# A change to a kernel

A Trainium2 kernel in Tile. Each change is traced through the code before it is run; then its result is given, and at the end why.

## The inputs

From the reference program:

~~~python
D_MODEL = 1024
BATCH = 1
SEQ = 256
DEPTH = 2
N_MEM = 256
RMS_EPS = 1e-6
MAX_POS_OFFSET = 1024
MASK_VALUE = -1e30
SSM_GROUPS = 32
SSM_GROUP_CH = 16
SSM_WIDTH = SSM_GROUPS * SSM_GROUP_CH
SSM_STATE = 64
MLA_HEADS = 8
MLA_Q_RANK = 512
MLA_KV_RANK = 256
MLA_NOPE = 64
MLA_ROPE = 32
MLA_V = 64
MLA_WIDTH = MLA_HEADS * MLA_V
ROPE_THETA = 10000.0
Q_BLOCK = 128
HG_HEADS = 4
HG_DK = 128
HG_DV = 128
HG_WIDTH = HG_HEADS * HG_DK
HG_CHUNK = 64
X_HEADS = 4
X_HEAD_DIM = 128
X_WIDTH = X_HEADS * X_HEAD_DIM
D_FF = -(-(8 * D_MODEL) // (3 * 256)) * 256
N_BRANCH = 3
IN_SPLITS = [SSM_WIDTH, MLA_Q_RANK, MLA_KV_RANK, MLA_ROPE,
             HG_HEADS * HG_DK, HG_HEADS * HG_DK, HG_HEADS * HG_DV, HG_HEADS * HG_DV,
             N_BRANCH * D_MODEL]
D_IN = sum(IN_SPLITS)
HEAD_DIM = 64
A_HEADS = 8
A_KV = 1
A_WINDOW = 128
A_QBLOCK = 128
B_HEADS = 8
B_KV = 2
CMP_LEN = 32
CMP_STRIDE = 16
CMP_HIDDEN = 256
SLC_LEN = 64
SLC_TOPN = 8
WIN_LEN = 512
B_QBLOCK = 128
C_HEADS = 16
def setup_inputs(seed=0):
    out = dict(first_inputs(seed))
    for name, value in second_inputs(seed + 1).items():
        if name != "x":
            out[name + "_2"] = value
    return out
def setup_inputs(seed=0):
    import zlib
    import numpy as np
    out = dict(_drawn_inputs(seed))
    spreads = {}
    factors = {'ssm_lam_re': 64.0,
     'ssm_lam_im': 3.712,
     'ssm_b_re': 5.275,
     'ssm_b_im': 5.169,
     'ssm_c_re': 5.256,
     'ssm_c_im': 5.194,
     'ssm_log_step': 3.943,
     'mla_q_norm': 8.0,
     'mla_kv_norm': 4.61,
     'norm_cross': 7.441,
     'norm_mem': 4.862,
     'b_ada_2': 8.0,
     'norm_g_2': 8.0,
     'a_sinks_2': 22.211,
     'cmp_pe_k_2': 8.0,
     'cmp_w1_k_2': 5.437,
     'cmp_w2_k_2': 5.116,
     'cmp_pe_v_2': 8.0,
     'final_g_2': 7.38}
    for name, (base, spread) in spreads.items():
        noise = np.random.default_rng([zlib.crc32(name.encode()), seed]).standard_normal(out[name].shape)
        drawn = base * np.exp(spread * noise) if base else spread * noise
        out[name] = __import__('jax').numpy.asarray(drawn.astype(out[name].dtype))
    for name, factor in factors.items():
        out[name] = (out[name] * factor).astype(out[name].dtype)
    return out
~~~

## The kernel

This version passes the check below. Parts that the changes do not touch are left out, as marked.

~~~python
import math
from contextlib import ExitStack
import numpy as np
import concourse.bass as bass
import concourse.tile as tile
from concourse import mybir
F32 = mybir.dt.float32
F32R = mybir.dt.float32r
BF16 = mybir.dt.bfloat16
I32 = mybir.dt.int32
AF = mybir.ActivationFunctionType
ALU = mybir.AluOpType
AX = mybir.AxisListType
PSUM = bass.MemoryType.PSUM
P = 128
NT = 2
D = 1024
EPS = 1e-6
NEG = -1e30
# ... lines 20 to 44 left out
    masks = np.concatenate([np.where(i[None, :] > i[:, None], NEG, 0.0), np.where(i[None, :] <= i[:, None], NEG, 0.0),
                            cm.reshape(P, -1)], 1).astype(np.float32)
# ... lines 47 to 81 left out
    tm = np.zeros((P, 9, P), np.float32)
# ... lines 83 to 109 left out
    main, _, tm, lm, masks = constants()
# ... lines 111 to 115 left out
        u, ql, kv, kr, hq, hf, hi, hg, gt = [w[:, edges[i]:edges[i + 1]] for i in range(9)]
# ... lines 117 to 139 left out
        br, bi = (a[n][l].transpose(1, 0, 2) for n in ("ssm_b_re", "ssm_b_im"))
# ... lines 141 to 154 left out
    qa, ka, va, za, qb, kc, vc, ks, vs, kw, vw, gb, zb = [e[:, sz[i]:sz[i + 1]] for i in range(13)]
# ... lines 156 to 173 left out
class Net:
    def __init__(self, ctx, tc, A, dbg=None):
        self.tc, self.nc, self.A, self.dbg = tc, tc.nc, A, dbg or {}
        self.cat = constants()[1]
        mk = lambda n, b, **k: ctx.enter_context(tc.tile_pool(name=n, bufs=b, **k))
# ... lines 179 to 185 stand in the diff
    def t(self, shape, tag, dtype=F32, bufs=1, pool=None):
        self.n += 1
        return (pool or self.wk).tile(list(shape), dtype, name=f"{tag}_{self.n}", tag=tag, bufs=bufs)
    def s(self, slot, shape, dtype=F32):
        w = {"E": 2048, "G": 1024, "M": 1024, "H": 512, "B": 512, "Q": 256}[slot[0]]
        n = int(np.prod(shape[1:]))
        assert n <= w, (slot, shape)
        t = self.t([P, w], slot, dtype)[:shape[0], :n]
        if len(shape) == 2:
            return t
        names = "abcd"[:len(shape) - 1]
        return t.rearrange(f"p ({' '.join(names)}) -> p {' '.join(names)}", **dict(zip(names, shape[1:])))
    def ps(self, pool, shape, tag):
        self.n += 1
        return pool.tile(list(shape), F32, name=f"{tag}_{self.n}", tag=tag)
    def accb(self, shape=(P, 512)):
        return self.ps(self.acc, shape, "acc")
    def trb(self, shape=(P, 512)):
# ... lines 204 to 209 stand in the diff
    def dump(self, name, ap):
        if name in self.dbg:
            self.nc.gpsimd.dma_start(self.dbg[name], ap)
    def bcast(self, name, n, tag, bufs=1):
# ... lines 214 to 217 left out
        nc, A = self.nc, self.A
# ... lines 219 to 227 left out
        nc, A = self.nc, self.A
# ... lines 229 to 232 left out
        b = self.cp.tile([P, 512], BF16, name="maskb")
        nc.vector.tensor_copy(b, mraw)
        self.maskb = {"causal": b[:, :P], "swa": b[:, P:2 * P], "cmp": b[:, 2 * P:]}
    def setup_hgrn(self):
        nc, A = self.nc, self.A
        self.tm = self.cp.tile([P, 9, P], F32R, name="tm")
        tm = self.tm.rearrange("p l q -> p (l q)")
# ... lines 240 to 249 left out
    def piece(self, src, cw, nk):
        nc = self.nc
        raw = self.t([P, 512], "raw", pool=self.rawp, bufs=None)[:, :nk * cw].rearrange("p (k c) -> p k c", k=nk)
        nc.sync.dma_start(raw, src)
        hi = self.t([P, 512], "whi", F32R, pool=self.hip, bufs=None)[:, :nk * cw].rearrange("p (k c) -> p k c", k=nk)
        nc.scalar.copy(hi, raw)
        lo = self.t([P, 512], "wlo", F32R, pool=self.lop, bufs=None)[:, :nk * cw].rearrange("p (k c) -> p k c", k=nk)
        nc.vector.tensor_sub(lo, raw, hi)
        return hi, lo
    def pieces(self, name, c, kt):
        W = self.A[name]
        cw = W.shape[3]
        return [(k, min(PK, kt - k), cw, W[c][:, k:k + min(PK, kt - k), :]) for k in range(0, kt, PK)]
    def mm3(self, ps, l, r, first, last):
        nc = self.nc
        nc.tensor.matmul(ps, l[0], r[0], start=first, stop=False)
        nc.tensor.matmul(ps, l[0], r[1], start=False, stop=False)
# ... lines 267 to 284 stand in the diff
        nc = self.nc
        w = parts[0].shape[1]
        r = self.t([P, w], tag, bufs=2)
        if len(parts) > 1:
            nc.gpsimd.tensor_add(r, parts[0], parts[1])
            src = r
        else:
            src = parts[0]
        nc.gpsimd.tensor_scalar(r, src, 1.0 / n, EPS, op0=ALU.mult, op1=ALU.add)
        r2 = self.t([P, w], tag + "b", bufs=2)
        nc.gpsimd.tensor_tensor(r2, r, self.nhalf[:, :w], op=ALU.pow)
        return r2
    def ssq(self, src, tag):
        n = src.shape[1]
        s = self.t([P, 1], tag, bufs=2)
        j = self.t([P, 512], "junk", BF16)
        self.nc.scalar.activation(j[:, :n], src, AF.Square, accum_out=s)
        return s
    def transT(self, src, kt, t, tag, scale=None, slots=None):
        if slots:
            hi, lo = self.s(slots[0], [P, kt, P], F32R), self.s(slots[1], [P, kt, P], F32R)
        else:
            hi, lo = self.t([P, kt, P], f"{tag}h{t}", F32R), self.t([P, kt, P], f"{tag}l{t}", F32R)
        self.transT_into(src, kt, hi, lo, 0, scale)
        return hi, lo
    def transT_into(self, src, kt, hi, lo, k_at, scale=None):
        nc = self.nc
        for b in range(0, kt, 4):
            nb = min(4, kt - b)
            pt = self.trb([P, 4, P])[:, :nb]
            for j in range(nb):
                nc.tensor.transpose(pt[:, j, :], src[:, (b + j) * P:(b + j + 1) * P], self.ident)
            h, l = hi[:, k_at + b:k_at + b + nb, :], lo[:, k_at + b:k_at + b + nb, :]
            if scale is None:
                nc.scalar.copy(h, pt)
                nc.vector.tensor_sub(l, pt, h.bitcast(F32))
            else:
                nc.scalar.mul(h, pt, scale)
                nc.vector.scalar_tensor_tensor(l, pt, scale, h.bitcast(F32), op0=ALU.mult, op1=ALU.subtract)
# ... lines 324 to 331 left out
    def sincos(self, ang, k, s, c, sign=1.0):
# ... lines 333 to 337 left out
        nc.vector.tensor_scalar(ang, ang, PI_IN, -PI_IN, op0=ALU.min, op1=ALU.max)
# ... lines 339 to 345 stand in the diff
        order = [h for b in range(step) for h in range(b, nh, step)]
        for h0 in range(0, nh, hp):
            hs = order[h0:h0 + hp]
# ... lines 349 to 374 left out
            pts = self.t([P, hp * nkt, P], "probT", bufs=2)
            self.copy(pts, pt)
# ... lines 377 to 382 stand in the diff
        nc = self.nc
# ... lines 384 to 391 left out
        S = {"knT": [], "kp": [], "qnT": [], "V": []}
# ... lines 393 to 410 left out
    def mla_qkv(self, l, S):
        nc = self.nc
        KT = self.s("E0", [96, 8, 256])
# ... lines 414 to 418 left out
                nc.vector.tensor_copy(kf[:, :, 64:], S["kp"][t].unsqueeze(1).to_broadcast([P, 4, 32]))
# ... lines 420 to 425 left out
        QT = [self.s(f"M{t}", [96, 8, P]) for t in range(NT)]
        for i in range(2):
            pqq = self.proj(S["qnT"], f"wuq{l}", i, 4)
            for t in range(NT):
                q = self.t([P, 512], "w2a", bufs=2)[:, :384].rearrange("p (h d) -> p h d", h=4)
                src = pqq[t].rearrange("p (h d) -> p h d", h=4)
                nc.scalar.copy(q[:, :, :64], src[:, :, :64])
                tmp = self.t([P, 2, 4, 16], "qpet")
                self.rope1(None, src[:, :, 64:80], src[:, :, 80:96],
                           self.mcos[:, t, :].unsqueeze(1).to_broadcast([P, 4, 16]),
                           self.msin[:, t, :].unsqueeze(1).to_broadcast([P, 4, 16]),
# ... lines 437 to 457 stand in the diff
        r = self.t([P, 8], "rden", bufs=2)[:, :n]
        nc.vector.reciprocal(r, den[:, :n])
        nc.vector.tensor_mul(y.rearrange("p (h d) -> p h d", h=n), o, self.bc(r, o.shape[2]))
    def headsT(self, src, out, w=P, slot=None):
        n = src.shape[1] // w
        tp = self.trb([P, 4, P])[:w, :n]
        for j in range(n):
            self.nc.tensor.transpose(tp[:, j, :], src[:, j * w:(j + 1) * w], self.ident)
        self.copy(out, tp)
    def hg_f(self, l, hT):
        nc = self.nc
        lb = self.lower() if l else None
        S = {"lfh": [], "lfl": [], "kT": [], "qT": [], "V": [], "G": []}
        ps = self.proj(hT, f"win{l}", 2, 8)
# ... lines 472 to 497 left out
        for t in range(NT):
            tp = self.trb([P, 4, P])
            for j in range(4):
                nc.tensor.transpose(tp[:, j, :], aa[t][:, j * P:(j + 1) * P], self.ident)
            kT = self.s(f"H{10 + t}", [P, 4, P])
            nc.scalar.copy(kT, tp)
            S["kT"].append(kT)
# ... lines 505 to 511 stand in the diff
            nc.vector.scalar_tensor_tensor(th, th, 1.0, ps[t], op0=ALU.add, op1=ALU.mult)
            tp = self.trb([P, 4, P])
            for j in range(4):
                nc.tensor.transpose(tp[:, j, :], th[:, j * P:(j + 1) * P], self.ident)
            qT = self.s(f"H{12 + t}", [P, 4, P])
            nc.scalar.mul(qT, tp, 0.5)
# ... lines 518 to 529 stand in the diff
            nc.vector.scalar_tensor_tensor(th, th, 1.0, ps[t], op0=ALU.add, op1=ALU.mult)
# ... lines 531 to 542 stand in the diff
                    for half in range(2):
                        d = self.atb([P, 512])
                        for i, (a, b) in enumerate(((0, 4),) if half == 0 else ((4, 7), (7 + t, 8 + t))):
                            T = self.tm[:, a:b, :].rearrange("p l t -> p (l t)")
# ... lines 547 to 587 left out
    def hg_out(self, S):
        nc = self.nc
        outT = []
        for t in range(NT):
            o = self.accb([P, 4, P])
            for h in range(4):
                A = S["A"][t, h // 2]
                nc.tensor.matmul(o[:, h, :], A[0][:, h % 2, :], S["V"][t][:, h * P:(h + 1) * P], start=True, stop=t == 0)
                if t == 1:
                    nc.tensor.matmul(o[:, h, :], A[1][:, h % 2, :], S["V"][0][:, h * P:(h + 1) * P], start=False, stop=True)
# ... lines 598 to 615 left out
        nc, A = self.nc, self.A
        sg = self.cst("sgn")
        raw = self.t([P, 3, 32], "s5raw")
# ... lines 619 to 621 left out
        st, a, ph, th, w1, w2, w3, w4, hs, cre, cim, rho = (f[:, i, :] for i in range(12))
# ... lines 623 to 635 left out
        nc.scalar.activation(w1, a, AF.Tanh, scale=0.5)
# ... lines 637 to 641 left out
        cb, sb = self.t([P, 32, 16], "s5cb"), self.t([P, 32, 16], "s5sb")
        nc.vector.tensor_mul(base, self.bc(th, 16), self.cst("cidx").unsqueeze(1).to_broadcast([P, 32, 16]))
        self.sincos(flat(ang), flat(k), flat(pi), flat(pr))
        self.sincos(flat(base), flat(kb), flat(sb), flat(cb), sign=sg)
        nc.scalar.activation(hs, ph, AF.Sin, scale=0.5)
# ... lines 647 to 676 left out
    def s5_build(self, l, q, T):
# ... lines 678 to 686 left out
        X, Y, CX, CY = (bcr[:, i] for i in range(4))
# ... lines 688 to 691 left out
# ... lines 692 to 712 stand in the diff
        tmp = self.s("B9", [P, 8, 4, 16])
        nc.vector.tensor_mul(cT, m4(CX), b4(T["pr"][:, gs, 4:8]))
        nc.vector.tensor_mul(tmp, m4(CY), b4(T["pi"][:, gs, 4:8]))
# ... lines 716 to 718 left out
        lo = lambda v: v[:, gs, 0:8].unsqueeze(2).to_broadcast([P, 8, 8, 8])
        hi = lambda v: v[:, gs, 8:16].unsqueeze(3).to_broadcast([P, 8, 8, 8])
        nc.vector.tensor_mul(cs, lo(T["cb"]), hi(T["cb"]))
        nc.vector.tensor_mul(tmp, lo(T["sb"]), hi(T["sb"]))
# ... lines 723 to 725 left out
        nc.vector.tensor_mul(tmp, lo(T["sb"]), hi(T["cb"]))
# ... lines 727 to 732 left out
    def s5_apply(self, q, W, u, gT):
        nc = self.nc
        uc = W["io"].rearrange("p t g h -> p t (g h)")
# ... lines 736 to 752 stand in the diff
        nc.vector.tensor_mul(V2, V, W["cs"])
# ... lines 754 to 760 stand in the diff
        w = self.s("B8", [P, 512])
        nc.vector.tensor_mul(w, sw, W["sn"])
        V2 = self.s("B9", [P, 512])
# ... lines 764 to 776 stand in the diff
# ... lines 777 to 780 left out
        nc.scalar.activation(a, a, AF.Tanh, scale=math.sqrt(2.0 / math.pi))
        nc.vector.scalar_tensor_tensor(a, a, 1.0, y, op0=ALU.add, op1=ALU.mult)
        self.dump(f"s5g{q}", a)
        for t in range(NT):
# ... lines 785 to 791 stand in the diff
            v = self.t([P, 512], f"s5u{t}")
            self.copy(v, ps[t])
            u.append(v)
        gT = []
# ... lines 796 to 806 stand in the diff
        self.xs = [self.cp.tile([P, D], F32, name=f"x{t}") for t in range(NT)]
# ... lines 808 to 819 left out
    def lower(self):
# ... lines 821 to 836 left out
# ... lines 837 to 843 stand in the diff
            self.nc.scalar.activation(g, ps[t], AF.Tanh, scale=0.5)
            out.append(g)
        return out
    def gains(self, l):
        nc, A = self.nc, self.A
# ... lines 849 to 853 left out
    def mixer(self, l):
        nc, A = self.nc, self.A
        g = self.bcast(f"norm_mix{l}", D, "gbc")
        hT = self.normT(self.xs, g)
# ... lines 858 to 883 stand in the diff
                nc.vector.scalar_tensor_tensor(y, gt[t], 1.0, ps[t], op0=ALU.add, op1=ALU.mult)
# ... lines 885 to 891 stand in the diff
                for t in range(NT):
                    a = self.s(f"Q{2 + t}", [P, 256])
                    nc.scalar.activation(a, ps[t][:, 256:], AF.Tanh, scale=0.5)
                    nc.vector.scalar_tensor_tensor(a, a, 1.0, ps[t][:, :256], op0=ALU.add, op1=ALU.mult)
                    nc.vector.scalar_tensor_tensor(a, gt[t][:, s * 256:(s + 1) * 256], 1.0, a, op0=ALU.add, op1=ALU.mult)
                    m = mg[t][:, j * 256:(j + 1) * 256]
                    nc.vector.scalar_tensor_tensor(m, a, 0.5, m, op0=ALU.mult, op1=ALU.add)
# ... lines 899 to 905 stand in the diff
            ps = [[self.accb() for _ in range(NT)] for _ in range(2)]
            W = self.A[name]
            todo = []
            for k in range(kt):
                for c in range(2):
                    w = self.piece(W[c][:, k:k + 1, :], 512, 1)
# ... lines 912 to 921 left out
        for c in range(2):
            ps = self.proj(lhs, name, c, kt, tm=3 * c)
            for t in range(NT):
                x = self.xs[t][:, c * 512:(c + 1) * 512]
                if gate is None:
                    nc.vector.tensor_add(x, x, ps[t])
                else:
# ... lines 929 to 948 stand in the diff
            k = self.t([P, 512], "w2a", bufs=2)
# ... lines 950 to 967 stand in the diff
            q = self.t([P, 512], "w2a", bufs=2)
            self.copy(q, ps[t])
            qT = self.s(f"H{4 + t}", [P, 4, P])
            self.headsT(q, qT)
            o = self.accb([P, 4, P])
            den = self.t([P, 8], "den", bufs=2)
# ... lines 974 to 979 left out
    def ffn(self, l):
        nc = self.nc
        g = self.bcast(f"norm_ffn{l}", D, "gbc")
        hT = self.normT(self.xs, g)
        E = [self.s(f"E{t}", [P, 16, P], F32R) for t in range(NT)]
        Hs = [self.s(f"H{i}", [P, 4, P], F32R) for i in range(14)]
        def at(i, k, n):
            if k < 8:
                return E[i // 2][:, (i % 2) * 8 + k:(i % 2) * 8 + k + n, :]
# ... lines 989 to 1013 stand in the diff
            for t in range(NT):
                self.dump(f"xf{l}{t}", self.xs[t])
        g = self.bcast("normf", D, "gbc")
# ... lines 1017 to 1019 left out
    def ada_start(self, l):
        nc, A = self.nc, self.A
        c = self.t([P, 8], "adac")
        nc.gpsimd.dma_start(c, A["c"])
        th = self.t([P, 8], "adat")
        nc.scalar.activation(th, c, AF.Tanh, scale=0.5)
        nc.vector.scalar_tensor_tensor(th, th, 1.0, c, op0=ALU.add, op1=ALU.mult)
        nc.vector.tensor_scalar(th, th, 0.5, None, op0=ALU.mult)
# ... lines 1028 to 1049 stand in the diff
    def norm_ada(self, l):
        nc = self.nc
        g = self.bcast(f"normg{l}", D, "gbc")
        e = self.s("E1", [P, 2, D])
        shift, scale = self.ada_row(l, 0, e[:, 0, :]), self.ada_row(l, 1, e[:, 1, :])
        gate = self.ada_row(l, 2, self.s("G0", [P, D]))
        nc.vector.scalar_tensor_tensor(g, scale, 1.0, g, op0=ALU.add, op1=ALU.mult)
# ... lines 1057 to 1062 left out
    def rope2(self, ps, t, slot):
        nc = self.nc
        r = self.cst("rope").rearrange("p (t a f) -> p t a f", t=NT, a=4)[:, t]
        x = ps.rearrange("p (h a f) -> p h a f", a=2, f=32)
        out = self.s(slot, [P, 512])
        o = out.rearrange("p (h a f) -> p h a f", a=2, f=32)
        tmp = self.s("B7", [P, 8, 2, 32])
        nc.vector.tensor_mul(o, x, r[:, 0:2].unsqueeze(1).to_broadcast([P, 8, 2, 32]))
        nc.vector.tensor_mul(tmp[:, :, 0], x[:, :, 1], r[:, 2].unsqueeze(1).to_broadcast([P, 8, 32]))
        nc.vector.tensor_mul(tmp[:, :, 1], x[:, :, 0], r[:, 3].unsqueeze(1).to_broadcast([P, 8, 32]))
        nc.vector.tensor_add(o, o, tmp)
        return out
    def silu2(self, ps, slot):
        nc = self.nc
        z = self.s(slot, [P, 512])
        nc.scalar.activation(z, ps, AF.Tanh, scale=0.5)
        nc.vector.scalar_tensor_tensor(z, z, 1.0, ps, op0=ALU.add, op1=ALU.mult)
        return z
# ... lines 1081 to 1087 stand in the diff
        U2 = self.s("B4", [P, 2, 256])
# ... lines 1089 to 1101 left out
        for i in range(4):
            w = self.s(("B0", "B1", "B2", "B8")[i], [P, 2, 256])
            nc.gpsimd.dma_start(w, A[f"w1{n}"][:, 8 + 2 * i:10 + 2 * i, :])
            w1.append(w)
        wj = lambda j: big[:, j] if j < 8 else w1[(j - 8) // 2][:, j % 2]
# ... lines 1107 to 1113 stand in the diff
                                 start=j == 0, stop=j == 15)
        y = hp[:, :, :30]
# ... lines 1116 to 1118 left out
        nc.vector.tensor_mul(a, a, y)
# ... lines 1120 to 1126 stand in the diff
            r = self.t([P, 2, 15], "cmk")
            nc.vector.tensor_copy(r.rearrange("p g c -> p (g c)"), out[:, :30])
            return r
        for m in range(2):
# ... lines 1131 to 1137 stand in the diff
        return r
    def even(self):
        nc, A = self.nc, self.A
        sc = 0.125
        hT, gate = self.norm_ada(0)
        sinks = self.bcast("sinks", 8, "sinks")
        KT = self.s("E0", [P, 4, 256])
        keys, V, gl, Q = [], [], [], {}
        ps = self.proj(hT, "wev", 2, 8)
# ... lines 1147 to 1150 left out
        ps = self.proj(hT, "wevv", 0, 8)
        for t in range(NT):
            v = self.s(f"H{t}", [P, 448])
            self.copy(v, ps[t][:, :448])
            V.append(v)
            s = self.t([P, 3, 8], f"ngl{t}")
# ... lines 1157 to 1183 stand in the diff
            f = self.t([P, 3, 8], "nf", bufs=2)
            acc = Y[t][:, 1, :].rearrange("p (h d) -> p h d", h=8)
            for br in range(2):
                o = self.accb([P, 8, 64])
                self.softmax_av(8, lambda h: hs(Q[1, t], h),
# ... lines 1189 to 1195 stand in the diff
                    nc.vector.tensor_mul(acc, o, self.bc(f[:, 1 + br, :], 64))
                else:
                    y = self.t([P, 512], "w2a", bufs=2).rearrange("p (h d) -> p h d", h=8)
# ... lines 1199 to 1220 left out
            nc.vector.tensor_scalar(f[:, 0, :], f[:, 0, :], self.cst("valid")[:, t:t + 1], None, op0=ALU.mult)
            y = self.t([P, 512], "w2a", bufs=2).rearrange("p (h d) -> p h d", h=8)
# ... lines 1223 to 1237 stand in the diff
                nc.vector.tensor_mul(y, y, Z[c, t])
                self.transT_into(y, 4, oT[t][0], oT[t][1], 4 * c, scale=0.5)
        self.residual(oT, out, 8, gate=gate)
    def odd(self):
        nc = self.nc
        hT, gate = self.norm_ada(1)
# ... lines 1244 to 1271 stand in the diff
            self.dump(f"xe{t}", self.xs[t])
# ... lines 1273 to 1279 left out
def build(tc, A, out, dbg=None):
# ... lines 1281 to 1285 left out
def kernel(**inputs):
# ... lines 1287 to 1291 left out
    arrays, A = {}, {}
    for name, a in lay.items():
        arrays[f"in_{name}_dram"] = a
        A[name] = nc.dram_tensor(f"in_{name}_dram", a.shape, mybir.dt.from_np(a.dtype), kind="ExternalInput").ap()
# ... lines 1296 to 1300 left out
~~~

## The check

Each version is built for the chip and then run in the instruction-level simulator with its race detector on. The run must end, and the outputs must be finite and agree with the reference within bounds. A version can fail by a data race, a semaphore race, a deadlock, NaN or inf, wrong values, a read of memory that it has not written, or a refusal by the build. The simulator fills memory that was never written with NaN and refuses most reads of bytes that still belong to an earlier tile. Tile gives a tile its slot at its first write; tiles of one tag take their slots in the order in which the code first writes them, while other ready work may be reordered; a deadlock over slots is found when the kernel is built. The race detector takes semaphore waits and drains, with what follows from them, as order. Queue order serves between TensorE's matmuls and transposes, except in the row-tile case below; on another engine it does not order a compute instruction's write after an earlier compute instruction's read, whatever the distance. It also counts as data races, when nothing orders them, two engines on one PSUM bank and 32-partition quadrant, reads included; two matmuls from different row tiles of one tiling mode into one bank and quadrant; and two Pool instructions in which different Q7 cores both read or both write the same 16 partitions, the cores being counted from each operand's start partition. A wait on an engine's compute instruction covers its earlier compute instructions. Most reads of SBUF or PSUM bytes last written under another tensor's name are refused, padding included.

## Change 1, to the kernel above

~~~diff
--- before.py
+++ after.py
@@ -179,7 +179,8 @@
         self.cp = mk("const", 1)
         self.rawp, self.hip, self.lop = mk("raw", 5), mk("whi", 5), mk("wlo", 5)
         self.wk = mk("work", 1)
-        self.acc, self.psT, self.psA = mk("acc", 4, space=PSUM), mk("psT", 2, space=PSUM), mk("psA", 2, space=PSUM)
+        self.acc, self.psT, self.psA, self.psS = mk("acc", 3, space=PSUM), mk("psT", 2, space=PSUM), mk("psA", 2, space=PSUM), mk("psS", 1, space=PSUM)
+        self.fq = []
         self.drp = mk("spill", 1, space=bass.MemoryType.DRAM)
         self.n = 0
         self.evc = 0
@@ -204,6 +205,26 @@
         return self.ps(self.psT, shape, "tr")
     def atb(self, shape=(P, 512)):
         return self.ps(self.psA, shape, "at")
+    def sb(self, shape=(P, 512)):
+        return self.ps(self.psS, shape, "sb")
+    def later(self, gen):
+        self.fq.append(gen)
+    def fill(self, n):
+        while n > 0 and self.fq:
+            try:
+                next(self.fq[0])
+                n -= 1
+            except StopIteration:
+                self.fq.pop(0)
+    def drain(self):
+        while self.fq:
+            self.fill(1)
+    def run(self, gen):
+        try:
+            while True:
+                next(gen)
+        except StopIteration as e:
+            return e.value
     def cst(self, name):
         o, n = self.cat[name]
         return self.cst_t[:, o:o + n]
@@ -267,18 +288,27 @@
         nc.tensor.matmul(ps, l[1], r[0], start=False, stop=last)
     def kpair(self, lhs, k):
         return lhs(k) if callable(lhs) else (lhs[0][:, k, :], lhs[1][:, k, :])
-    def proj(self, lhs, name, c, kt, tm=0, nt=NT):
+    def proj_y(self, lhs, name, c, kt, tm=0, nt=NT, every=0):
         cw = self.A[name].shape[3]
         ps = [self.accb([P, cw]) for _ in range(nt)]
-        todo = []
+        held = []
         for k, _, cw, src in self.pieces(name, c, kt):
-            w = self.piece(src, cw, 1)
-            for t in range(nt):
-                todo.append((t if k >= kt - tm else -1, k, t, w))
-        todo.sort(key=lambda e: e[:3])
-        for _, k, t, (hi, lo) in todo:
-            self.mm3(ps[t], self.kpair(lhs[t], k), (hi[:, 0, :], lo[:, 0, :]), k == 0, k == kt - 1)
+            hi, lo = self.piece(src, cw, 1)
+            mm = lambda t, k=k, hi=hi, lo=lo: self.mm3(ps[t], self.kpair(lhs[t], k), (hi[:, 0, :], lo[:, 0, :]), k == 0, k == kt - 1)
+            if k >= kt - tm:
+                held.append(mm)
+            else:
+                for t in range(nt):
+                    mm(t)
+            if every and k % every == every - 1:
+                self.fill(1)
+            yield
+        for t in range(nt):
+            for mm in held:
+                mm(t)
         return ps
+    def proj(self, *a, **k):
+        return self.run(self.proj_y(*a, **k))
     def copy(self, out, in_):
         self.nc.scalar.copy(out, in_)
     def rstd(self, parts, n, tag):
@@ -339,7 +369,7 @@
         nc.scalar.activation(s, ang, AF.Sin, scale=sign)
         nc.scalar.activation(k, ang, AF.Abs)
         nc.scalar.activation(c, k, AF.Sin, scale=-1.0, bias=self.hpi)
-    def softmax_av(self, nh, qT, kT, nk, masks, v, scale, o, den, sink=None, step=1):
+    def softmax_av(self, nh, qT, kT, nk, masks, v, scale, o, den, sink=None, step=1, fill=0):
         nc = self.nc
         hp = min(nh, 512 // nk)
         nkt = nk // P
@@ -377,6 +407,7 @@
             for j, h in enumerate(hs):
                 for k in range(nkt):
                     nc.tensor.matmul(o[:, h, :], pts[:, j * nkt + k, :], v(h, k), start=k == 0, stop=k == nkt - 1)
+            self.fill(fill)
     def bc(self, ap, n):
         return ap.unsqueeze(2).to_broadcast([P, ap.shape[1], n])
     def rope1(self, pe, x1, x2, cs, sn, tmp, o1, o2):
@@ -437,21 +468,17 @@
                            (tmp[:, 0], tmp[:, 1]), q[:, :, 64:80], q[:, :, 80:96])
                 self.headsT(q.rearrange("p h d -> p (h d)"), QT[t][:, i * 4:i * 4 + 4, :], w=96)
         S["KT"], S["QT"] = KT, QT
-    def mla_attn(self, S):
-        nc = self.nc
-        outT = []
-        for t in range(NT):
-            nk = (t + 1) * P
-            o = self.accb([P, 8, 64])
-            den = self.t([P, 8], "den", bufs=2)
-            self.softmax_av(8, lambda h: S["QT"][t][:, h, :], lambda h: S["KT"][:, h, :nk], nk,
-                            [(t * P, self.maskb["causal"])], lambda h, k: S["V"][k][:, h * 64:(h + 1) * 64],
-                            1.0 / math.sqrt(96.0), o, den)
-            y = self.t([P, 512], "w2a", bufs=2)
-            self.divide(y, o, den)
-            self.dump(f"att_oT{t}", y)
-            outT.append(self.transT(y, 4, t, "oT"))
-        return outT
+    def mla_attn(self, S, t, fill=0):
+        nk = (t + 1) * P
+        o = self.accb([P, 8, 64])
+        den = self.t([P, 8], "den", bufs=2)
+        self.softmax_av(8, lambda h: S["QT"][t][:, h, :], lambda h: S["KT"][:, h, :nk], nk,
+                        [(t * P, self.maskb["causal"])], lambda h, k: S["V"][k][:, h * 64:(h + 1) * 64],
+                        1.0 / math.sqrt(96.0), o, den, fill=fill)
+        y = self.t([P, 512], "w2a", bufs=2)
+        self.divide(y, o, den)
+        self.dump(f"att_oT{t}", y)
+        return self.transT(y, 4, t, "oT")
     def divide(self, y, o, den):
         nc = self.nc
         n = o.shape[1]
@@ -505,7 +532,7 @@
         return S
     def hg_q(self, l, hT, S):
         nc = self.nc
-        ps = self.proj(hT, f"win{l}", 1, 8)
+        ps = yield from self.proj_y(hT, f"win{l}", 1, 8)
         for t in range(NT):
             th = self.t([P, 512], "w2a", bufs=2)
             nc.scalar.activation(th, ps[t], AF.Tanh, scale=0.5)
@@ -518,12 +545,12 @@
             S["qT"].append(qT)
     def hg_v(self, l, hT, S, gnh):
         nc = self.nc
-        ps = self.proj(hT, f"win{l}", 3, 8)
+        ps = yield from self.proj_y(hT, f"win{l}", 3, 8)
         for t in range(NT):
             v = self.s(f"H{t}", [P, 512])
             nc.scalar.copy(v, ps[t])
             S["V"].append(v)
-        ps = self.proj(hT, f"win{l}", 4, 8)
+        ps = yield from self.proj_y(hT, f"win{l}", 4, 8)
         for t in range(NT):
             th = self.s(f"H{2 + t}", [P, 512])
             nc.scalar.activation(th, ps[t], AF.Tanh, scale=0.5)
@@ -531,12 +558,13 @@
             th3 = th.rearrange("p (h d) -> p h d", h=4)
             nc.vector.tensor_mul(th3, th3, gnh.unsqueeze(1).to_broadcast([P, 4, P]))
             S["G"].append(th)
-    def hg_scores(self, S):
-        nc = self.nc
-        koff = self.s("H14", [P, 4, P])
-        S["A"] = {}
-        for t in range(NT):
-            for hp in range(2):
+    def hg_scores(self, S, t, hp):
+        nc = self.nc
+        if t + hp == 0:
+            S["koff"], S["A"] = self.s("H14", [P, 4, P]), {}
+        koff = S["koff"]
+        if True:
+            if True:
                 E = self.s(f"E{1 - hp}", [P, 2, 8, P])
                 for j in range(2):
                     h = hp * 2 + j
@@ -692,21 +720,21 @@
         nc.vector.tensor_mul(bT, m4(X), b4(T["Lr"][:, gs, :]))
         nc.vector.tensor_mul(tmp, m4(Y), b4(T["Li"][:, gs, :]))
         nc.vector.tensor_add(bT, bT, tmp)
-        kp = self.trb([64, 8, 16])
+        kp = self.sb([64, 8, 16])
         for g in range(8):
             nc.tensor.matmul(kp[:, g, :], bT[:, g].rearrange("p t h -> p (t h)"), CX[:, g, :], start=True, stop=True)
         K = self.t([64, 8, 16], "s5K")
         nc.vector.tensor_add(K, kp, dd)
         both = self.s("B2", [P, 4, 8, 16])
         tz = both[0:64]
-        tp = self.trb([64, 4, P])
+        tp = self.sb([64, 4, P])
         for i in range(4):
             nc.tensor.matmul(tp[:, i, :], self.cst("pt")[:64].rearrange("p (t m) -> p t m", t=4)[:, i, :],
                              K.rearrange("p g h -> p (g h)"), start=True, stop=True)
         self.copy(tz.rearrange("p t g h -> p t (g h)"), tp)
         bL = self.s("G0", [64, 8, P])
         for hf in range(2):
-            tp = self.trb([64, 4, P])
+            tp = self.sb([64, 4, P])
             for i in range(4):
                 nc.tensor.transpose(tp[:, i, :], bT[:, hf * 4 + i].rearrange("p t h -> p (t h)"), self.ident)
             self.copy(bL[:, hf * 4:hf * 4 + 4, :], tp)
@@ -736,17 +764,17 @@
         for t in range(NT):
             for r in range(4):
                 nc.scalar.dma_start(uc[t * 32:(t + 1) * 32, r, :], u[t][r:P:4, q * P:(q + 1) * P])
-        up = self.trb([64, 8, 64])
+        up = self.sb([64, 8, 64])
         for g in range(8):
             nc.tensor.transpose(up[:, g, :], uc.rearrange("c t n -> c (t n)")[:, g:512:8], self.ident[64:, 64:])
         U = self.s("B10", [64, 8, 64])
         self.copy(U, up)
-        vp = self.trb([P, 512])
+        vp = self.sb([P, 512])
         for g in range(8):
             nc.tensor.matmul(vp[:, g * 64:(g + 1) * 64], W["bL"][:, g, :], U[:, g, :], start=True, stop=True)
         V, w = self.s("B7", [P, 512]), self.s("B8", [P, 512])
         nc.scalar.copy(V, vp)
-        sw = self.trb([P, 512])
+        sw = self.sb([P, 512])
         nc.tensor.matmul(sw, self.cst("swap"), V, start=True, stop=True)
         nc.vector.tensor_mul(w, sw, W["sn"])
         V2 = self.s("B9", [P, 512])
@@ -754,7 +782,7 @@
         nc.vector.tensor_add(V2, V2, w)
         X = self.s("B7", [P, 512])
         nc.vector.tensor_tensor_scan(X, W["rho"], V2, 0.0, op0=ALU.mult, op1=ALU.add)
-        sw = self.trb([P, 512])
+        sw = self.sb([P, 512])
         nc.tensor.matmul(sw, self.cst("swap"), X, start=True, stop=True)
         R = self.t([P, 8, 65], "s5R")
         nc.gpsimd.memset(R[:, :, 0:1], 0.0)
@@ -764,13 +792,13 @@
         nc.vector.tensor_mul(V2, X, W["cs"])
         g3 = lambda v: v.rearrange("p (g c) -> p g c", g=8)
         nc.vector.tensor_sub(R[:, :, 1:65], g3(V2), g3(w))
-        yp = self.trb([64, 8, 64])
+        yp = self.sb([64, 8, 64])
         for g in range(8):
             nc.tensor.matmul(yp[:, g, :], U[:, g, :], W["tz"][:, :, g, :], start=True, stop=False)
             nc.tensor.matmul(yp[:, g, :], R[:, g, 0:64], W["cT"][:, g].rearrange("p t h -> p (t h)"), start=False, stop=True)
         yc = W["io"]
         self.copy(yc, yp.rearrange("c g (t h) -> c t g h", t=4))
-        tp = self.trb([P, 64, 4])
+        tp = self.sb([P, 64, 4])
         for t in range(4):
             nc.tensor.transpose(tp[:, :, t], yc[:, t].rearrange("c g h -> c (g h)"), self.ident[64:, 64:])
         y = tp.rearrange("p c t -> p (c t)")
@@ -785,7 +813,7 @@
             s, hi, lo = a[:, t * P:(t + 1) * P], gT[t][0][:, q, :], gT[t][1][:, q, :]
             nc.scalar.mul(hi, s, 0.5)
             nc.vector.scalar_tensor_tensor(lo, s, 0.5, hi.bitcast(F32), op0=ALU.mult, op1=ALU.subtract)
-    def s5(self, l, hT, T, W):
+    def s5_in(self, l, hT):
         ps = self.proj(hT, f"win{l}", 5, 8)
         u = []
         for t in range(NT):
@@ -796,11 +824,7 @@
         for t in range(NT):
             g = self.t([P, 8, P], ("xn", "gbc")[t], F32R)
             gT.append((g[:, 0:4, :], g[:, 4:8, :]))
-        for q in range(4):
-            self.s5_apply(q, W, u, gT)
-            if q < 3:
-                W = self.s5_build(l, q + 1, T)
-        return gT
+        return u, gT
     def prepare(self):
         nc, A = self.nc, self.A
         self.setup()
@@ -837,7 +861,7 @@
         nc.vector.tensor_scalar(e[3], e[2], -1.0, 1.0, op0=ALU.mult, op1=ALU.add)
         return e[2], e[3]
     def gate(self, l, hT, i, c):
-        ps = self.proj(hT, f"win{l}", 6 + 2 * i + c, 8)
+        ps = yield from self.proj_y(hT, f"win{l}", 6 + 2 * i + c, 8)
         out = []
         for t in range(NT):
             g = self.t([P, 512], f"gate{t}")
@@ -858,26 +882,42 @@
         gq, gkv, gn = self.gains(l)
         T = self.s5_tables(l)
         W = self.s5_build(l, 0, T)
-        gT = self.s5(l, hT, T, W)
+        u, gT = self.s5_in(l, hT)
         M = self.mla_lat(l, hT, gq, gkv)
         if l == 0:
             self.setup_masks()
             self.setup_hgrn()
         H = self.hg_f(l, hT)
+        self.s5_apply(0, W, u, gT)
         self.mla_qkv(l, M)
-        oM = self.mla_attn(M)
-        self.hg_q(l, hT, H)
-        self.hg_scores(H)
-        self.hg_v(l, hT, H, gn)
-        mg = [self.s(f"M{t}", [P, D]) for t in range(NT)]
+        W = self.s5_build(l, 1, T)
+        mg = []
+        def first():
+            mg.extend(self.s(f"M{t}", [P, D]) for t in range(NT))
+            for c in range(2):
+                gt = yield from self.gate(l, hT, 1, c)
+                ps = yield from self.proj_y(oM, f"wmo{l}", c, 4)
+                for t in range(NT):
+                    nc.vector.scalar_tensor_tensor(mg[t][:, c * 512:(c + 1) * 512], gt[t], 1.0, ps[t], op0=ALU.add, op1=ALU.mult)
+        self.later(self.hg_q(l, hT, H))
+        oM = [self.mla_attn(M, 0, fill=3)]
+        self.s5_apply(1, W, u, gT)
+        self.later(self.hg_v(l, hT, H, gn))
+        oM.append(self.mla_attn(M, 1, fill=3))
+        W = self.s5_build(l, 2, T)
+        self.drain()
+        self.later(first())
+        for i in range(4):
+            self.hg_scores(H, i // 2, i % 2)
+            self.fill(6)
+            if i == 1:
+                self.s5_apply(2, W, u, gT)
+                W = self.s5_build(l, 3, T)
+        self.s5_apply(3, W, u, gT)
+        oH = self.hg_out(H)
+        self.drain()
         for c in range(2):
-            gt = self.gate(l, hT, 1, c)
-            ps = self.proj(oM, f"wmo{l}", c, 4)
-            for t in range(NT):
-                nc.vector.scalar_tensor_tensor(mg[t][:, c * 512:(c + 1) * 512], gt[t], 1.0, ps[t], op0=ALU.add, op1=ALU.mult)
-        oH = self.hg_out(H)
-        for c in range(2):
-            gt = self.gate(l, hT, 2, c)
+            gt = self.run(self.gate(l, hT, 2, c))
             ps = self.proj(oH, f"who{l}", c, 4)
             for t in range(NT):
                 y = gt[t]
@@ -885,7 +925,7 @@
                 m = mg[t][:, c * 512:(c + 1) * 512]
                 nc.vector.tensor_add(m, m, y)
         for c in range(2):
-            gt = self.gate(l, hT, 0, c)
+            gt = self.run(self.gate(l, hT, 0, c))
             for s in range(2):
                 j = 2 * c + s
                 ps = self.proj(gT, f"wglu{l}", j, 4, tm=3 if j == 3 else 0)
@@ -899,7 +939,9 @@
         for t in range(NT):
             self.dump(f"mg{l}{t}", mg[t])
         mT = [self.transT(mg[t], 8, t, "hT", scale=0.5) for t in range(NT)]
+        eT = self.mem_norm(l)
         self.residual(mT, f"wout{l}", 8)
+        return eT
     def residual(self, lhs, name, kt, gate=None, kmajor=False):
         nc = self.nc
         if kmajor:
@@ -929,20 +971,23 @@
                     y = self.t([P, 512], "w2a", bufs=2)
                     nc.vector.tensor_mul(y, ps[t], gate[:, c * 512:(c + 1) * 512])
                     nc.vector.tensor_add(x, x, y)
-    def mem_kv(self, l):
+    def mem_norm(self, l):
         nc, A = self.nc, self.A
         g = self.s("G0", [P, D])
         nc.gpsimd.dma_start(g, A[f"norm_mem{l}"].partition_broadcast(P).rearrange("p o n -> p (o n)"))
         mT = []
         for t in range(NT):
-            m = self.s(f"M{t}", [P, D])
-            nc.gpsimd.dma_start(m, A["mem"][t * P:(t + 1) * P, :])
-            s = [self.ssq(m[:, c * 512:(c + 1) * 512], f"ssq{c}") for c in range(2)]
-            r = self.rstd(s, D, "rs")
-            nc.vector.scalar_tensor_tensor(m, m, r, g, op0=ALU.mult, op1=ALU.mult)
+            m = [self.s(f"B{4 * t + c + 4}", [P, 512]) for c in range(2)]
+            for c in range(2):
+                nc.gpsimd.dma_start(m[c], A["mem"][t * P:(t + 1) * P, c * 512:(c + 1) * 512])
+            r = self.rstd([self.ssq(m[c], f"ssq{c}") for c in range(2)], D, "rs")
             e = self.s(f"E{t}", [P, 16, P], F32R)
-            self.transT_into(m, 8, e[:, 0:8, :], e[:, 8:16, :], 0)
+            for c in range(2):
+                nc.vector.scalar_tensor_tensor(m[c], m[c], r, g[:, c * 512:(c + 1) * 512], op0=ALU.mult, op1=ALU.mult)
+                self.transT_into(m[c], 4, e[:, 0:8, :], e[:, 8:16, :], 4 * c)
             mT.append((e[:, 0:8, :], e[:, 8:16, :]))
+        return mT
+    def mem_k(self, l, mT):
         KT = [self.s(f"H{i}", [P, 2, 256]) for i in range(2)]
         ps = self.proj(mT, f"wxkv{l}", 0, 8)
         for t in range(NT):
@@ -950,18 +995,21 @@
             self.copy(k, ps[t])
             for i in range(2):
                 self.headsT(k[:, i * 256:(i + 1) * 256], KT[i][:, :, t * P:(t + 1) * P])
+        return KT
+    def mem_v(self, l, mT):
         V = []
         ps = self.proj(mT, f"wxkv{l}", 1, 8)
         for t in range(NT):
             v = self.s(f"H{2 + t}", [P, 512])
             self.copy(v, ps[t])
             V.append(v)
-        return KT, V
-    def cross(self, l):
+        return V
+    def cross(self, l, mT):
         nc = self.nc
         g = self.bcast(f"norm_cross{l}", D, "gbc")
+        V = self.mem_v(l, mT)
         hT = self.normT(self.xs, g)
-        KT, V = self.mem_kv(l)
+        KT = self.mem_k(l, mT)
         ps = self.proj(hT, f"wxq{l}", 0, 8, tm=3)
         oT = []
         for t in range(NT):
@@ -989,25 +1037,24 @@
             if k < 20:
                 return Hs[3 * i + (k - 8) // 4][:, (k - 8) % 4:(k - 8) % 4 + n, :]
             return Hs[12 + i // 2][:, (i % 2) * 2 + k - 20:(i % 2) * 2 + k - 20 + n, :]
-        cvec, d = self.ada_start(l)
+        self.later(self.ada(l))
         for c in range(11):
-            ps = self.proj(hT, f"wgu{l}", c, 8)
+            ps = self.proj(hT, f"wgu{l}", c, 8, every=2)
             for t in range(NT):
                 a = self.s(f"Q{2 * (c % 2) + t}", [P, 256])
                 nc.scalar.activation(a, ps[t][:, :256], AF.Tanh, scale=0.5)
                 nc.vector.scalar_tensor_tensor(a, a, 1.0, ps[t][:, :256], op0=ALU.add, op1=ALU.mult)
                 nc.vector.scalar_tensor_tensor(a, a, 0.5, ps[t][:, 256:], op0=ALU.mult, op1=ALU.mult)
                 self.transT_into(a, 2, at(2 * t, 2 * c, 2), at(2 * t + 1, 2 * c, 2), 0)
-            if 1 <= c < 7:
-                self.ada(l, c - 1, cvec, d)
         H = [lambda k, t=t: (at(2 * t, k, 1)[:, 0, :], at(2 * t + 1, k, 1)[:, 0, :]) for t in range(NT)]
+        self.drain()
         self.residual(H, f"wdn{l}", 22, kmajor=True)
     def block1(self):
         for l in range(2):
-            self.mixer(l)
+            eT = self.mixer(l)
             for t in range(NT):
                 self.dump(f"xm{l}{t}", self.xs[t])
-            self.cross(l)
+            self.cross(l, eT)
             for t in range(NT):
                 self.dump(f"xc{l}{t}", self.xs[t])
             self.ffn(l)
@@ -1028,22 +1075,27 @@
         d = self.drp.tile([1, 3 * D], F32, name=f"adad{l}", tag=f"adad{l}")
         self.adad.append(d)
         return th, d
-    def ada(self, l, j, cvec, d):
+    def ada(self, l):
         nc, A = self.nc, self.A
-        acc = self.s("H14", [P, 512])
-        for k in range(8):
-            raw = self.t([P, 512], "raw", pool=self.rawp, bufs=None)
-            nc.sync.dma_start(raw, A[f"wada{l}"][j][:, k, :])
-            if k == 0:
-                nc.vector.tensor_scalar(acc, raw, cvec[:, 0:1], None, op0=ALU.mult)
-            else:
-                nc.vector.scalar_tensor_tensor(acc, raw, cvec[:, k:k + 1], acc, op0=ALU.mult, op1=ALU.add)
-        ps = self.atb([1, 512])
-        nc.tensor.matmul(ps, self.cst("ones"), acc, start=True, stop=True)
-        b = self.t([P, 512], "w2a", bufs=2)[0:1, :]
-        nc.gpsimd.dma_start(b, A[f"bada{l}"][:, j * 512:(j + 1) * 512])
-        nc.vector.tensor_add(b, b, ps)
-        nc.gpsimd.dma_start(d[:, j * 512:(j + 1) * 512], b)
+        cvec, d = self.ada_start(l)
+        for j in range(6):
+            acc = self.s("H14", [P, 512])
+            for k in range(8):
+                raw = self.t([P, 512], "raw", pool=self.rawp, bufs=None)
+                nc.sync.dma_start(raw, A[f"wada{l}"][j][:, k, :])
+                if k == 0:
+                    nc.vector.tensor_scalar(acc, raw, cvec[:, 0:1], None, op0=ALU.mult)
+                else:
+                    nc.vector.scalar_tensor_tensor(acc, raw, cvec[:, k:k + 1], acc, op0=ALU.mult, op1=ALU.add)
+                if k < 7:
+                    yield
+            ps = self.atb([1, 512])
+            nc.tensor.matmul(ps, self.cst("ones"), acc, start=True, stop=True)
+            b = self.t([P, 512], "w2a", bufs=2)[0:1, :]
+            nc.gpsimd.dma_start(b, A[f"bada{l}"][:, j * 512:(j + 1) * 512])
+            nc.vector.tensor_add(b, b, ps)
+            nc.gpsimd.dma_start(d[:, j * 512:(j + 1) * 512], b)
+            yield
     def ada_row(self, l, i, r):
         self.nc.gpsimd.dma_start(r, self.adad[l][:, i * D:(i + 1) * D].partition_broadcast(P).rearrange("p o n -> p (o n)"))
         return r
@@ -1081,7 +1133,7 @@
     def compress(self, n, src):
         nc, A = self.nc, self.A
         full = self.s("Q0", [P, 256])
-        tp = self.trb([P, NT, P])
+        tp = self.sb([P, NT, P])
         for t in range(NT):
             nc.tensor.transpose(tp[:, t, :], src[t], self.ident)
         self.copy(full, tp.rearrange("p t q -> p (t q)"))
@@ -1107,7 +1159,7 @@
         nw = A[f"w2{n}"].shape[2]
         w2 = self.s("Q1", [P, 2, P])[:, :, :nw]
         nc.gpsimd.dma_start(w2, A[f"w2{n}"])
-        hp = self.trb([P, 2, 32])
+        hp = self.sb([P, 2, 32])
         for m in range(2):
             for j in range(16):
                 nc.tensor.matmul(hp[:, m, :30], wj(j)[:, m * P:(m + 1) * P], U[:, j].rearrange("p g c -> p (g c)"),
@@ -1120,7 +1172,7 @@
         nc.scalar.activation(a, a, AF.Tanh, scale=math.sqrt(2.0 / math.pi))
         nc.vector.scalar_tensor_tensor(a, a, 1.0, y, op0=ALU.add, op1=ALU.mult)
         nc.vector.tensor_scalar(a, a, 0.5, None, op0=ALU.mult)
-        out = self.trb([P, P])
+        out = self.sb([P, P])
         if n == "k":
             for m in range(2):
                 nc.tensor.matmul(out[:, :30], w2[:, m, :], a[:, m, :], start=m == 0, stop=m == 1)
@@ -1131,7 +1183,7 @@
             nc.tensor.matmul(out[:30, :64], a[:, m, :], w2[:, m, :], start=m == 0, stop=m == 1)
         v = self.t([30, 64], "cmv")
         nc.vector.tensor_copy(v, out[:30, :64])
-        sp = self.trb([P, 64])
+        sp = self.sb([P, 64])
         nc.tensor.matmul(sp, self.cst("sel")[:30, :], v, start=True, stop=True)
         r = self.s("B6", [P, 8, 64])
         nc.vector.tensor_mul(r, sp.unsqueeze(1).to_broadcast([P, 8, 64]), self.bc(self.cst("blk"), 64))
@@ -1157,27 +1209,30 @@
             nc.scalar.activation(s, ps[t][:, 448:472].rearrange("p (b h) -> p b h", b=3), AF.Tanh, scale=0.5)
             nc.vector.tensor_scalar(s, s, 1.0, 0.5, op0=ALU.add, op1=ALU.mult)
             gl.append(s)
-        kc = self.compress("k", [k[:, 128:256] for k in keys])
-        vc = self.compress("v", [v[:, 64:192] for v in V])
         def queries(c):
-            ps = self.proj(hT, "wev", c, 8)
+            ps = yield from self.proj_y(hT, "wev", c, 8)
             for t in range(NT):
                 q = self.rope2(ps[t], t, f"H{12 + t}")
                 Q[c, t] = self.s(f"H{2 + 2 * c + t}", [P, 4, P])
                 self.headsT(q, Q[c, t])
         hs = lambda T, h: T[(h % 2) * 64:(h % 2) * 64 + 64, h // 2, :]
         Y = [self.s(f"M{t}", [P, 2, 512]) for t in range(NT)]
-        queries(0)
+        self.run(queries(0))
+        Z = {}
+        self.later(queries(1))
         for t in range(NT):
             nk = (t + 1) * P
             o = self.accb([P, 8, 64])
             den = self.t([P, 8], "den", bufs=2)
             masks = [(t * P, self.maskb["causal"])] + ([(0, self.maskb["swa"])] if t else [])
             self.softmax_av(8, lambda h: hs(Q[0, t], h), lambda h: KT[(h % 2) * 64:(h % 2) * 64 + 64, 0, :nk], nk, masks,
-                            lambda h, k: V[k][:, 0:64], sc, o, den, sink=sinks, step=2)
+                            lambda h, k: V[k][:, 0:64], sc, o, den, sink=sinks, step=2, fill=2)
             self.divide(Y[t][:, 0, :], o, den)
             self.dump(f"oa{t}", Y[t][:, 0, :])
-        queries(1)
+        self.drain()
+        kc = self.compress("k", [k[:, 128:256] for k in keys])
+        vc = self.compress("v", [v[:, 64:192] for v in V])
+        self.later(self.gates_z(hT, "wev", 3, Z, 6))
         for t in range(NT):
             nk = (t + 1) * P
             den = self.t([P, 3, 8], "den3", bufs=2)
@@ -1189,7 +1244,7 @@
                                 lambda h: KT[(h % 2) * 64:(h % 2) * 64 + 64, 2 + br, :nk], nk,
                                 [(t * P, self.maskb["causal"])],
                                 lambda h, k: V[k][:, 192 + br * 128 + (h % 2) * 64:192 + br * 128 + (h % 2) * 64 + 64],
-                                sc, o, den[:, 1 + br, :], step=2)
+                                sc, o, den[:, 1 + br, :], step=2, fill=1)
                 nc.vector.reciprocal(f[:, 1 + br, :], den[:, 1 + br, :])
                 nc.vector.tensor_mul(f[:, 1 + br, :], f[:, 1 + br, :], gl[t][:, 1 + br, :])
                 if br == 0:
@@ -1223,15 +1278,16 @@
             nc.vector.tensor_mul(y, oc, self.bc(f[:, 0, :], 64))
             nc.vector.tensor_add(acc, acc, y)
             self.dump(f"ob{t}", Y[t][:, 1, :])
-        self.gated(hT, "wev", 3, Y, 6, "weo", gate)
-    def gated(self, hT, name, c0, Y, h0, out, gate):
+        self.drain()
+        self.gated(Z, Y, "weo", gate)
+    def gates_z(self, hT, name, c0, Z, h0):
+        for c in range(2):
+            ps = yield from self.proj_y(hT, name, c0 + c, 8)
+            for t in range(NT):
+                Z[c, t] = self.silu2(ps[t], f"H{h0 + 2 * c + t}")
+    def gated(self, Z, Y, out, gate):
         nc = self.nc
         oT = [(self.t([P, 8, P], f"hTh{t}", F32R), self.t([P, 8, P], f"hTl{t}", F32R)) for t in range(NT)]
-        Z = {}
-        for c in range(2):
-            ps = self.proj(hT, name, c0 + c, 8)
-            for t in range(NT):
-                Z[c, t] = self.silu2(ps[t], f"H{h0 + 2 * c + t}")
         for c in range(2):
             for t in range(NT):
                 y = Y[t][:, c, :]
@@ -1244,28 +1300,32 @@
         KT = self.s("E0", [P, 8, 256])
         Y = [self.s(f"M{t}", [P, 2, 512]) for t in range(NT)]
         hs = lambda T, h: T[(h % 2) * 64:(h % 2) * 64 + 64, h // 2, :]
+        QT, V, Z = {}, {}, {}
+        def qkv(c):
+            ps = yield from self.proj_y(hT, "wod", 2 + c, 8)
+            for t in range(NT):
+                self.headsT(self.rope2(ps[t], t, f"H{12 + t}"), KT[:, 4 * c:4 * c + 4, t * P:(t + 1) * P])
+            ps = yield from self.proj_y(hT, "wod", c, 8)
+            for t in range(NT):
+                QT[c, t] = self.s(f"H{4 + 2 * c + t}", [P, 4, P])
+                self.headsT(self.rope2(ps[t], t, f"H{12 + t}"), QT[c, t])
+            ps = yield from self.proj_y(hT, "wod", 4 + c, 8)
+            for t in range(NT):
+                V[c, t] = self.s(f"H{2 * c + t}", [P, 512])
+                self.copy(V[c, t], ps[t])
+        self.run(qkv(0))
         for c in range(2):
-            QT, V = {}, {}
-            ps = self.proj(hT, "wod", 2 + c, 8)
-            for t in range(NT):
-                self.headsT(self.rope2(ps[t], t, f"H{12 + t}"), KT[:, 4 * c:4 * c + 4, t * P:(t + 1) * P])
-            ps = self.proj(hT, "wod", c, 8)
-            for t in range(NT):
-                QT[t] = self.s(f"H{4 + 2 * c + t}", [P, 4, P])
-                self.headsT(self.rope2(ps[t], t, f"H{12 + t}"), QT[t])
-            ps = self.proj(hT, "wod", 4 + c, 8)
-            for t in range(NT):
-                V[t] = self.s(f"H{2 * c + t}", [P, 512])
-                self.copy(V[t], ps[t])
+            self.later(qkv(1) if c == 0 else self.gates_z(hT, "wod", 6, Z, 8))
             for t in range(NT):
                 nk = (t + 1) * P
                 o = self.accb([P, 8, 64])
                 den = self.t([P, 8], "den", bufs=2)
-                self.softmax_av(8, lambda h: hs(QT[t], h), lambda h: hs(KT[:, 4 * c:4 * c + 4], h)[:, :nk], nk,
+                self.softmax_av(8, lambda h: hs(QT[c, t], h), lambda h: hs(KT[:, 4 * c:4 * c + 4], h)[:, :nk], nk,
                                 [(t * P, self.maskb["causal"])],
-                                lambda h, k: V[k][:, h * 64:(h + 1) * 64], 0.125, o, den, step=2)
+                                lambda h, k: V[c, k][:, h * 64:(h + 1) * 64], 0.125, o, den, step=2, fill=3)
                 self.divide(Y[t][:, c, :], o, den)
-        self.gated(hT, "wod", 6, Y, 8, "woo", gate)
+            self.drain()
+        self.gated(Z, Y, "woo", gate)
     def block2(self, out):
         self.even()
         for t in range(NT):
~~~

### Trace

1. The hunks in order.
   - Pools: `acc` goes from 4 to 3, `psT` 2 and `psA` 2 stay, a new `psS` has 1; a queue `fq` is added.
   - New helpers: `sb`, `later`, `fill`, `drain`, `run`.
   - `proj` becomes the generator `proj_y`, which yields after each weight piece; `held` replaces the sort.
   - `softmax_av` fills after each head group.
   - `mla_attn` is split by `t`; `hg_q`, `hg_v` and `gate` become generators; `hg_scores` takes `t, hp`.
   - `s5_build`, `s5_apply` and `compress` move from `trb` to `sb`.
   - `s5` is split; `mixer` interleaves it with attention and projections.
   - `mem_kv` is split into `mem_norm` (slots B4, B5, B8, B9, G0, E0, E1), `mem_k` and `mem_v`.
   - `ffn` queues `ada` as a generator; `ada` holds H14 across yields.
   - `even` and `odd` interleave queries, gates and attention; Z becomes a dict filled by `gates_z`.

2. PSUM space. 3 + 2 + 2 + 1 = 8 tiles, each padded to one bank. The Trainium skill's PSUM page gives 8 banks of 2 KiB per partition, so this fits exactly. The largest `sb` tiles are `[64, 8, 64]`, `[P, 512]` and `[P, 64, 4]`: at most 512 fp32, one bank.

3. Does one `psS` slot suffice in `s5_apply`? The order is `up` written, copied to U; `vp` written, copied to V; `sw` written, read by `tensor_mul`; a second `sw`, read into `w`; `yp`, copied to `yc`; `tp`, read through `y`. Each tile's successor is written after the readers of its predecessor in the code, and `Y`-like reads of `tp` end before the next `sb` call in the following build. In `s5_build`, `kp` is read by `tensor_add(K, kp, dd)` before `tp` is written, and K feeds `tp`. Never two live at once; it closes.

4. `acc` during the mixer's interleaving. `mla_attn(M, 0)`: `nk` = 128, heads per group = 4, so two groups, each followed by `fill(3)`. Live: `o` plus the two tiles of `hg_q`'s `proj_y`, three in all. The six steps leave `hg_q` suspended after piece k=5. `o` is released by `divide`. `mla_attn(M, 1)`: `nk` = 256, two heads per group, four groups, 12 steps. The first fill takes k=6 and k=7, finishes `hg_q` (its Tanh and product release both tiles), then opens `hg_v` with two new tiles. Live: `o`, two. The last fill ends in `hg_v`'s second projection, whose two tiles follow the release of the first two by the copies into H0/H1. The maximum is 3, equal to the pool.

5. `first()` has 2 × (8 + 4) = 24 yields and the four `fill(6)` calls take 24. It is suspended at its last piece with two `acc` tiles while `hg_out` uses one at a time: `o` for t=0, then for t=1. Three again. `oM` is complete before `first()` is queued, and `mg`'s M0/M1 tiles are first written after `drain()`, when QT in M0/M1 has been read. This closes on the printed lines.

6. `proj_y` with `held`: for `tm=3`, kt=8, pieces k=5, 6, 7 are kept, three of five `whi`/`wlo` slots, and released in the final loop over t. For `wglu` with kt=4, tm=3, three also. In `residual` with `tm=3*c`, three. Legal. The lambda binds `k`, `hi`, `lo` by default arguments, so no late binding.

7. Now the users of `acc` that the diff does not alter. `residual` has
   `ps = [[self.accb() for _ in range(NT)] for _ in range(2)]`
   under `if kmajor:`, and `ffn` calls `self.residual(H, f"wdn{l}", 22, kmajor=True)`. That is 2 × 2 = 4 tiles of tag `acc`. The old pool had exactly 4; the new one has 3. Do the four live together?

8. The printed loop is `for k in range(kt): for c in range(2): w = self.piece(W[c][:, k:k + 1, :], 512, 1)`. Pieces come as (0,0), (0,1), (1,0), (1,1), … (21,0), (21,1): 44 of them, through `whi` and `wlo` with 5 slots each. The matmul lines are left out, but each of the four outputs accumulates over all 22 k, so no output's final matmul, and so no read of it, can come before a piece with k=21. Tiles (c0,t0), (c0,t1), (c1,t0) take the three slots. The fourth, (c1,t1) if written in loop order, has no slot until one of the first three is finished and read.

9. Could reordering of ready work rescue it? The first three tiles need pieces up to k=21. Every piece of one c serves both t, so each (k,1) piece stays occupied until the fourth tile's matmul has read it. Pieces (0,1), (1,1), (2,1), (3,1), (4,1) then fill all five `whi` slots and nothing frees them. Piece (5,0) or a later one cannot be written, so even (c0,t0) never reaches k=21. With another assignment of the starved tile, the pieces of its c pile up the same way. A sort within `todo` does not change this: 44 pieces pass through five slots, so matmuls must follow k closely for both c. The cycle is: fourth tile waits for an `acc` slot, that slot waits for k=21, k=21 waits for a `whi` slot, and that waits for the fourth tile's matmul.

10. The remaining places, briefly. `ada` in `ffn` has 48 yields; 11 projections with `every=2` give 44 fills, and `drain()` does the rest before the residual; H14 is reused in order by j. `drain()` before `residual` means no generator holds `acc` there, yet four are still wanted of three. `even` and `odd` hold `o` plus two, three at most on the printed lines; the compressed branch is left out.

11. Weighing. Steps 3 to 6 find the new interleavings that they trace within their slots. Step 9 finds a slot cycle in the unchanged k-major residual of `ffn`, reached in each of block 1's two layers and independent of schedule. Slot cycles are found at the build, before any value is computed. The forecast is a deadlock.

Verdict before the run: it deadlocks (chance of passing: 3 in 100).

### Result

The version deadlocked.

~~~text
DeadlockException: Deadlock detected!
Tile s5R_2086_7832 (needed by I-7833, InstMemset from kernel.py::788) is waiting for a slot of tag 's5R' of pool 'work' (bufs=1); all of that tag's slots are held by s5R_1947_7291.
Tile B6_2036_7634 (needed by I-7640, InstTensorTensor from kernel.py::753) is waiting for a slot of tag 'B6' of pool 'work' (bufs=1); all of that tag's slots are held by B6_1776_6696.
Tile B5_2035_7633 (needed by I-7636, InstTensorTensor from kernel.py::749) is waiting for a slot of tag 'B5' of pool 'work' (bufs=1); all of that tag's slots are held by B5_1775_6695.
Tile B11_2039_7643 (needed by I-7644, InstTensorCopy from kernel.py::757) is waiting for a slot of tag 'B11' of pool 'work' (bufs=1); all of that tag's slots are held by B11_1779_6705.
Tile B4_2167_8147 (needed by I-8148, InstDMACopy from kernel.py::710) is waiting for a slot of tag 'B4' of pool 'work' (bufs=1); all of that tag's slots are held by B4_2022_7586.
Tile s5dd_2168_8149 (needed by I-8150, InstDMACopy from kernel.py::712) is waiting for a slot of tag 's5dd' of pool 'work' (bufs=1); all of that tag's slots are held by s5dd_2023_7588.
Tile B1_2025_7593 (needed by I-7630, InstTensorTensor from kernel.py::742) is waiting for a slot of tag 'B1' of pool 'work' (bufs=1); all of that tag's slots are held by B1_1765_6655.
Tile E1_1899_7093 (needed by I-7094, InstDMACopy from kernel.py::850) is waiting for a slot of tag 'E1' of pool 'work' (bufs=1); all of that tag's slots are held by E1_1174_4484.
Tile acc_1590_5971 (needed by I-6245, InstMatmult from kernel.py::286) is waiting for a slot of tag 'acc' of pool 'acc' (bufs=3); all of that tag's slots are held by acc_1587_5968, acc_1588_5969, acc_1589_5970.
Tile whi_1622_6034 (needed by I-6035, InstTensorCopy from kernel.py::276) is waiting for a slot of tag 'whi' of pool 'whi' (bufs=5); all of that tag's slots are held by whi_1595_5980, whi_1601_5992, whi_1607_6004, whi_1613_6016, whi_1619_6028.
[cut]
~~~

## Trying a fix

Step 9 found this cycle. `acc_1590` is its fourth tile, refused by `acc_1587` to `acc_1589`. Counting three names per `piece`, `whi_1622` is piece (5,0), and its holders `whi_1595`, `1601`, `1607`, `1613`, `1619` are (0,1) to (4,1). The fourth tile needs a bank; drained `psS` has one.

~~~diff
--- before.py
+++ after.py
@@ -946,5 +946,5 @@
         nc = self.nc
         if kmajor:
-            ps = [[self.accb() for _ in range(NT)] for _ in range(2)]
+            ps = [[self.accb(), self.accb()], [self.accb(), self.sb()]]
             W = self.A[name]
             todo = []
~~~

The four k-major outputs now take three `acc` banks and the `psS` bank, so every piece can be consumed. PSUM stays at eight banks. The last S5 use of `sb` ends in the mixer, and the next is in a later mixer or in `compress`, so no second `sb` tile is live. The other s5 and B lines of the message look like followers in the next layer. The main risk is a fault in `even` or `odd`, whose compressed branch is left out. Chance of passing: 86 in 100.

The patched version passed the check.

The pass confirms that the fourth k-major tile was the missing slot, and it shows no second fault behind the first in `even` or `odd`; the patched version was not run on a chip. The patch cures the fault: every output has a bank and keeps its accumulation. It gives up only `psS` as a spare bank during the k-major residual, where `drain()` has already emptied the queue.

## Why change 1 failed

The rule is that a tile is first written only when a slot of its tag is free, so tiles that accumulate together need a slot each. It comes from the check's statement on slots and from the message. Before the change `acc` had 4 slots, exactly enough for the k-major branch's 2 × 2 outputs.

On a chip. The build stops while the instructions are being ordered, so no program exists and nothing reaches a chip.

The trace in hindsight. The forecast was right, and for the reported cause: steps 7 to 9 decided it. The one slip noted is in step 2: it names `[P, 64, 4]`, 256 fp32 per partition, among the largest `sb` tiles and omits `[64, 4, P]`, 512; each still fits one bank, so its count stands. Steps 8 and 9 leaned partly on left-out matmul lines, and the result bears them out. The patched version's pass settles the doubt over the three-slot interleavings in steps 4 and 5, and over the left-out compressed branch in step 10.

To carry over. When a change shrinks a tile pool, count the tiles of its tag that every caller keeps open together, unchanged callers such as a k-major accumulation included.
